# A change to a kernel

A Trainium2 kernel in raw Bass. Each change is traced through the code before it is run; then its result is given, and at the end why.

## The inputs

From the reference program:

~~~python
D_MODEL = 1024
BATCH = 1
SEQ = 4096
DEPTH = 1
DEC_BATCH = 8
DEC_SEQ = 8
PAST_LEN = 1024
PAGE_SIZE = 128
HEAD_DIM = 64
ROT_DIM = HEAD_DIM // 4
ROPE_THETA = 500000.0
EPS = 1e-6
A_HEADS = 6
A_KV_HEADS = 2
DILATED_PATTERNS = ((128, 1), (512, 4), (2048, 16))
WIN_MAX = max(w for w, _ in DILATED_PATTERNS)
B_HEADS = 6
B_KV_HEADS = 2
IDX_HEADS = 8
IDX_DIM = 64
TOPK_MAX = 256
Q_BLOCK = 128
C_HEADS = 4
MEM_LEN = 256
A_Q = A_HEADS * HEAD_DIM
A_KV = A_KV_HEADS * HEAD_DIM
B_Q = B_HEADS * HEAD_DIM
B_KV = B_KV_HEADS * HEAD_DIM
C_Q = C_HEADS * HEAD_DIM
MIX_WIDTH = A_Q + B_Q + C_Q
SPLIT_SIZES = (A_Q, A_KV, A_KV, A_Q, B_Q, B_KV, B_KV, IDX_HEADS * IDX_DIM, IDX_DIM, IDX_HEADS, B_Q, C_Q, C_Q)
SPLIT_POINTS = tuple(int(v) for v in np.cumsum(SPLIT_SIZES)[:-1])
IN_WIDTH = sum(SPLIT_SIZES)
kernel_name = 'hymba_dilated_dsa_memory_step'
_drawn_inputs = setup_inputs
def setup_inputs(seed: int = 0) -> dict:
    key = jax.random.key(seed)
    ks = jax.random.split(key, 20)
    f32 = jnp.float32
    n_pages = PAST_LEN // PAGE_SIZE
    n_phys = (DEC_BATCH * n_pages * 5) // 4
    lw = min(WIN_MAX, PAST_LEN)
    nrm = lambda k, shape, scale=1.0: jax.random.normal(k, shape, f32) * scale
    page_table = jax.random.permutation(ks[10], n_phys)[: DEC_BATCH * n_pages].reshape(DEC_BATCH, n_pages).astype(jnp.int32)
    return {
        'x_prompt': nrm(ks[0], (BATCH, SEQ, D_MODEL)),
        'x_sample': nrm(ks[1], (DEC_BATCH, DEC_SEQ, D_MODEL)),
        'mem_prompt': nrm(ks[2], (BATCH, MEM_LEN, D_MODEL)),
        'cache_win_k': nrm(ks[3], (DEPTH, DEC_BATCH, lw, A_KV_HEADS, HEAD_DIM)),
        'cache_win_v': nrm(ks[4], (DEPTH, DEC_BATCH, lw, A_KV_HEADS, HEAD_DIM)),
        'cache_dsa_k': nrm(ks[5], (DEPTH, n_phys, PAGE_SIZE, B_KV_HEADS, HEAD_DIM)),
        'cache_dsa_v': nrm(ks[6], (DEPTH, n_phys, PAGE_SIZE, B_KV_HEADS, HEAD_DIM)),
        'cache_idx_k': nrm(ks[7], (DEPTH, n_phys, PAGE_SIZE, IDX_DIM)),
        'cache_mem_k': nrm(ks[8], (DEPTH, DEC_BATCH, MEM_LEN, C_HEADS, HEAD_DIM)),
        'cache_mem_v': nrm(ks[9], (DEPTH, DEC_BATCH, MEM_LEN, C_HEADS, HEAD_DIM)),
        'page_table': page_table,
        'g_in': 1.0 + nrm(ks[11], (DEPTH, D_MODEL), 0.01),
        'w_in': nrm(ks[12], (DEPTH, D_MODEL, IN_WIDTH), D_MODEL ** -0.5),
        'w_out': nrm(ks[13], (DEPTH, MIX_WIDTH, D_MODEL), MIX_WIDTH ** -0.5),
        'g_mem': 1.0 + nrm(ks[14], (DEPTH, D_MODEL), 0.01),
        'w_mem_kv': nrm(ks[15], (DEPTH, D_MODEL, 2 * C_Q), D_MODEL ** -0.5),
        'g_final': 1.0 + nrm(ks[16], (D_MODEL,), 0.01),
    }
def setup_inputs(seed=0):
    import zlib
    import numpy as np
    out = dict(_drawn_inputs(seed))
    spreads = {}
    factors = {'g_in': 5.516, 'g_mem': 5.765, 'g_final': 5.715}
    for name, (base, spread) in spreads.items():
        noise = np.random.default_rng([zlib.crc32(name.encode()), seed]).standard_normal(out[name].shape)
        drawn = base * np.exp(spread * noise) if base else spread * noise
        out[name] = __import__('jax').numpy.asarray(drawn.astype(out[name].dtype))
    for name, factor in factors.items():
        out[name] = (out[name] * factor).astype(out[name].dtype)
    return out
~~~

## The kernel

This version passes the check below. Parts that the changes do not touch are left out, as marked.

~~~python
from contextlib import ExitStack
import numpy as np
import concourse.bass as bass
from concourse import mybir
F32 = mybir.dt.float32
BF16 = mybir.dt.bfloat16
U16 = mybir.dt.uint16
I32 = mybir.dt.int32
ALU = mybir.AluOpType
ACT = mybir.ActivationFunctionType
AX = mybir.AxisListType
P = 128
# ... lines 13 to 19 left out
PAGE = 128
# ... lines 21 to 24 left out
TOPK = 256
# ... lines 26 to 39 left out
def project_memory(nc, ins, outs, scr):
    with ExitStack() as ctx:
        def sb(name, shape, dt=F32):
            return ctx.enter_context(nc.sbuf_tensor("m_" + name, shape, dt))
        def sem(name):
            return ctx.enter_context(nc.semaphore("m_" + name))
# ... lines 46 to 78 left out
        def _(act):
            act.wait_ge(loaded, 64)
            for t in range(2):
                act.activation(junk[:, t, :], x[:, t, :], ACT.Square, accum_out=ssq[:, t:t + 1]).then_inc(squared, 1)
# ... lines 83 to 89 left out
        def _(dve):
            dve.wait_ge(loaded, 64)
            for k in range(KD):
                dve.tensor_scalar(w[:, k, :], w[:, k, :], g[:, k:k + 1], None, ALU.mult).then_inc(w_scaled, 1)
            dve.wait_ge(squared, 2)
            dve.tensor_scalar(ms[:, :], ssq[:, :], 1.0 / D, EPS, ALU.mult, ALU.add).then_inc(mean_done, 1)
# ... lines 96 to 123 left out
def project_tokens(nc, ins, outs, scr):
    NLAST = NT // 2
    with ExitStack() as ctx:
        def sb(name, shape, dt=F32):
            return ctx.enter_context(nc.sbuf_tensor("t_" + name, shape, dt))
        def sem(name):
            return ctx.enter_context(nc.semaphore("t_" + name))
# ... lines 131 to 159 left out
        def heads(p, a, n, b=None):
# ... lines 161 to 165 left out
        def _(sp):
# ... lines 167 to 190 left out
            def step(u, p, t, ahead):
# ... lines 192 to 204 left out
            step(0, 0, 0, 2)
            step(0, 1, 1, 3)
            with sp.Fori(1, NLAST - 1) as u:
                step(u, 0, 2 * u, 2 * u + 2)
                step(u, 1, 2 * u + 1, 2 * u + 3)
            u = NLAST - 1
            step(u, 0, 2 * u, "sample")
            step(u, 1, 2 * u + 1, None)
# ... lines 213 to 218 left out
        def _(act):
            def square(u, p):
                act.wait_ge(x_in[p], 16 * (u + 1))
                act.activation(junk[:, :], x[:, p, :], ACT.Square, accum_out=ssq[:, p:p + 1]).then_inc(squared, 1)
# ... lines 223 to 251 left out
            def step(u, p, start=False, prev=None, ahead=None):
# ... lines 253 to 264 left out
            step(0, 0, start=True, ahead=(0, 1))
            step(0, 1, start=True, prev=(0, 0), ahead=(1, 0))
            with act.Fori(1, NLAST) as u:
                step(u, 0, prev=(u - 1, 1), ahead=(u, 1))
                step(u, 1, prev=(u, 0), ahead=(u + 1, 0))
            step(NLAST, 0, prev=(NLAST - 1, 1))
# ... lines 271 to 273 left out
        def _(dve):
            def mean(u, p):
                dve.wait_ge(squared, 2 * u + p + 1)
                dve.tensor_scalar(ms[:, p:p + 1], ssq[:, p:p + 1], 1.0 / D, EPS, ALU.mult, ALU.add)\
# ... lines 278 to 287 left out
            def rotate(u, p, t):
# ... lines 289 to 292 left out
                for pair, part in ((True, 0), (False, 16)):
                    n = 16 if pair else 9
                    v = heads(p, AQ, 8, BQ) if pair else heads(p, IQ, 9)
                    ta, tb = turned_a[:, part:part + n, :], turned_b[:, part:part + n, :]
# ... lines 297 to 305 left out
                    dve.tensor_tensor(ta, v, trig(0, 16), ALU.mult)
                    dve.tensor_tensor(cut(tb, 0, 8), cut(v, 8, 16), trig(16, 24), ALU.mult)
                    last = dve.tensor_tensor(cut(tb, 8, 16), cut(v, 0, 8), trig(24, 32), ALU.mult)
                    last.then_inc(rope_step, 1)
                dve.wait_ge(rope_step, 2 * (2 * u + p + 1))
                dve.tensor_tensor(heads(p, AQ, 8, BQ), turned_a[:, 0:16, :].rearrange("q (s h) d -> q s h d", s=2),
                                  turned_b[:, 0:16, :].rearrange("q (s h) d -> q s h d", s=2), ALU.add)
                dve.tensor_tensor(heads(p, IQ, 9), turned_a[:, 16:25, :], turned_b[:, 16:25, :], ALU.add)
                dve.tensor_scalar(z[:, p, IW:IW + 8], z[:, p, IW:IW + 8], IDX_SCALE, None, ALU.mult)\
# ... lines 315 to 323 left out
            def gates(u, p):
                dve.wait_ge(exp_done, 3 * (2 * u + p + 1))
                dve.tensor_scalar(sig[:, :], sig[:, :], 1.0, None, ALU.add).then_inc(gate_step, 1)
# ... lines 327 to 329 left out
                for s, (a, n) in zip((0, 384, 768), ((AG, 384), (BG, 384), (CG, 256))):
                    last = dve.tensor_tensor(z[:, p, a:a + n], z[:, p, a:a + n], sig[:, s:s + n], ALU.mult)
                last.then_inc(gated, 1)
            def step(prev=None, prev_t=None, ahead=None, start=False, x_start=False):
# ... lines 334 to 349 left out
            for k in range(KD):
                dve.tensor_scalar(w[:, k, :], w[:, k, :], g[:, k:k + 1], None, ALU.mult).then_inc(w_scaled, 1)
            step(ahead=(0, 1), x_start=True)
            step(prev=(0, 0), prev_t=0, ahead=(1, 0), start=True)
            step(prev=(0, 1), prev_t=1, ahead=(1, 1), start=True)
            with dve.Fori(1, NLAST - 1) as u:
                step(prev=(u, 0), prev_t=2 * u, ahead=(u + 1, 0))
                step(prev=(u, 1), prev_t=2 * u + 1, ahead=(u + 1, 1))
            u = NLAST - 1
            step(prev=(u, 0), prev_t=2 * u, ahead=(u + 1, 0))
            step(prev=(u, 1), prev_t=2 * u + 1)
            step(prev=(NLAST, 0), prev_t=NT)
# ... lines 362 to 366 left out
                    if k % 4 == 0 and not start:
                        pe.wait_ge(xT_ready, 2 * (2 * u + p) + k // 4 - 1)
                    mm = pe.transpose(xp[k // 4][:, k % 4, :], x[:, p, k * P:(k + 1) * P], ident[:, :])
                    if k % 4 == 3:
                        mm.then_inc(x_turned, 1)
            def turn_z(u, p, start=False):
                pe.wait_ge(roped, 2 * u + p + 1)
                pe.wait_ge(pairs_packed, 4 * (2 * u + p + 1))
                cols = [z[:, p, IQ + P * i:IQ + P * (i + 1)] for i in range(4)]
                cols += [packed[:, p, i, :] for i in range(6)]
                cols += [z[:, p, CQ + P * i:CQ + P * (i + 1)] for i in range(2)]
                cols += [z[:, p, AK:AK + P], z[:, p, BK:BK + P], packed[:, p, 6, :]]
                for i, c in enumerate(cols):
                    if i % 4 == 0 and not (start and i < 8):
                        pe.wait_ge(qT_ready, 4 * (2 * u + p) + i // 4 - 1)
                    mm = pe.transpose(tp[i // 4 % 2][:, i % 4, :], c, ident[:, :])
                    if i % 4 == 3 or i == T_N - 1:
                        mm.then_inc(z_turned, 1)
            def tile(u, p, prev=None, ahead=None, start=False, prev_start=False):
                pe.wait_ge(xT_ready, 2 * (2 * u + p) + 2)
                for c, (a, n) in enumerate(ZCHUNKS):
                    if c == 2 and prev:
                        turn_z(*prev, start=prev_start)
                    if c == 5 and ahead:
                        turn_x(*ahead)
                    if not (start and c < 2):
                        pe.wait_ge(z_out, NZ * (2 * u + p) + c - 1)
                    for k in range(KD):
                        mm = pe.matmul(zp[(NZ * p + c) % 2][:, 0:n], xT[:, p, k, :], w[:, k, a:a + n],
                                       start=(k == 0), stop=(k == KD - 1))
                    mm.then_inc(z_ready, 1)
            pe.wait_ge(const_in, 48)
            turn_x(0, 0, start=True)
            pe.wait_ge(w_scaled, KD)
            tile(0, 0, ahead=(0, 1), start=True)
            tile(0, 1, prev=(0, 0), ahead=(1, 0), prev_start=True)
            with pe.Fori(1, NLAST) as u:
                tile(u, 0, prev=(u - 1, 1), ahead=(u, 1))
                tile(u, 1, prev=(u, 0), ahead=(u + 1, 0))
            tile(NLAST, 0, prev=(NLAST - 1, 1))
            turn_z(NLAST, 0)
class Tally:
    def __init__(self, sem, credit, per, tiles):
        self.sem, self.credit, self.per = sem, credit, per
        self.base = [credit + sum(p * n for p, n in zip(per[:g], tiles[:g])) for g in range(len(per))]
    def at(self, g, j, k):
        if isinstance(j, int):
            return self.base[g] + j * self.per[g] + k
        return j * self.per[g] + (self.base[g] + k)
class Attend:
    def __init__(self, kind, head, chunks):
        self.kind, self.head, self.chunks = kind, head, chunks
        if kind == "C":
            self.slot, self.half, self.out = T_CQ + head // 2, head % 2, (12 + head) * HD
        else:
            self.slot, self.half = (T_AQ if kind == "A" else T_BQ) + head % 3, head // 3
            self.out = (head if kind == "A" else 6 + head) * HD
def spans(lo, hi):
    return [(c, min(512, hi - c)) for c in range(lo, hi, 512)]
class Group:
    def __init__(self, tiles, idx, b_chunks, a_chunks, kinds):
        self.tiles, self.idx = tiles, idx
        self.width = sum(w for _, w in idx)
        order = (0, 3, 1, 4, 2, 5)
        self.heads = []
        if "B" in kinds:
            self.heads += [Attend("B", h, b_chunks) for h in order]
        self.n_b = len(self.heads)
        a_heads = [Attend("A", h, a_chunks) for h in order] if "A" in kinds else []
        c_heads = [Attend("C", h, [(0, MEM)]) for h in range(4)] if "C" in kinds else []
        while a_heads or c_heads:
            self.heads += a_heads[:1] + c_heads[:1]
            a_heads, c_heads = a_heads[1:], c_heads[1:]
        self.n_idx = 8 * len(idx)
        self.first = [0]
        for a in self.heads:
            self.first.append(self.first[-1] + len(a.chunks))
        self.n_att = self.first[-1]
# ... lines 445 to 455 stand in the diff
    WB = max([sum(w for _, w in a.chunks) for g in groups for a in g.heads if a.kind == "B"] + [W])
    SW = max(sum(w for _, w in a.chunks) for g in groups for a in g.heads)
    topk = any(a.kind == "B" for g in groups for a in g.heads)
    lastw = io["causal_width"]
    ptw = R if nseq == 1 else nseq * (R // nseq * (nseq + 1))
    with ExitStack() as ctx:
        def sb(name, shape, dt=F32):
            return ctx.enter_context(nc.sbuf_tensor(f"{tag}_{name}", shape, dt))
        def tally(name, credit, per):
            return Tally(ctx.enter_context(nc.semaphore(f"{tag}_{name}")), credit, [per(g) for g in groups], tiles)
        io["open"](ctx, sb)
        ident, q_sb = io["ident"], io["q"]
        S = sb("S", [R, 2, SW])
        PT = sb("PT", [P, 2, 4, ptw])
        o_sb = sb("o", [R, D])
        mc = sb("mc", [R, 2, 8])
        mjunk = sb("mjunk", [R, 2, 8])
        negm = sb("negm", [R, 2])
        lsum = sb("lsum", [R, 2])
        linv = sb("linv", [R, 2])
        zero_bias = sb("zero_bias", [R, MEM])
        if topk:
            X = sb("X", [R, W])
            relu = sb("relu", [R, 4, 512])
            Y = sb("Y", [R, W])
            GE = Y[:, :].bitcast(BF16)[:, 0:W]
            GT = Y[:, :].bitcast(BF16)[:, W:2 * W]
# ... lines 483 to 488 stand in the diff
            top8 = sb("top8", [R, 8])
            pick = sb("pick", [R, 8])
        SC = [ctx.enter_context(nc.psum_tensor(f"{tag}_SC{i}", [P, 512], F32)) for i in range(4)]
        TP = [ctx.enter_context(nc.psum_tensor(f"{tag}_TP{i}", [P, 4, R], F32)) for i in range(2)]
        OP = [ctx.enter_context(nc.psum_tensor(f"{tag}_OP{i}", [P, 512], F32)) for i in range(2)]
        n_heads = lambda g: len(g.heads)
        n_att = lambda g: g.n_att
        s_ready = tally("s_ready", 1, lambda g: g.s_all)
        relu_ready = tally("relu_ready", 1, lambda g: g.n_idx)
        idx_added = tally("idx_added", 4, lambda g: g.n_idx)
        s_biased = tally("s_biased", 1, n_att)
        max_ready = tally("max_ready", 1, n_heads)
        exp_done = tally("exp_done", 1, n_heads)
        p_turned = tally("p_turned", 1, n_att)
        pT_ready = tally("pT_ready", 2, n_att)
        pv_done = tally("pv_done", 2, n_att)
        inv_ready = tally("inv_ready", 1, n_heads)
        o_out = tally("o_out", 2, n_heads)
        step = tally("step", 1, lambda g: LINKS if g.idx else 0)
        q_in = tally("q_in", 16, lambda g: 32 if g.idx else 0)
        ac_in = tally("ac_in", 16, lambda g: 64 if g.n_att > g.first[g.n_b] else 0)
        b_in = tally("b_in", 16, lambda g: 32 if g.n_b else 0)
        bias_in = tally("bias_in", 16, lambda g: 16 if g.n_a else 0)
        causal_in = tally("causal_in", 16, lambda g: 16 if g.idx else 0)
        iw_in = tally("iw_in", 16, lambda g: 16 if g.idx else 0)
        o_stored = tally("o_stored", 16, lambda g: 32 if g.n_att > g.first[g.n_b] else 0)
        ob_stored = tally("ob_stored", 16, lambda g: 16 if g.n_b else 0)
        const_in = ctx.enter_context(nc.semaphore(f"{tag}_const_in"))
        keys_in = [ctx.enter_context(nc.semaphore(f"{tag}_keys_in{g}")) for g in range(len(groups) // 2 if io["n_keys"] else 0)]
        set_up = ctx.enter_context(nc.semaphore(f"{tag}_set_up"))
        passed = ctx.enter_context(nc.semaphore(f"{tag}_passed"))
        copied = ctx.enter_context(nc.semaphore(f"{tag}_copied"))
        sems = dict(s_ready=s_ready, s_biased=s_biased, idx_added=idx_added, step=step, q_in=q_in, ac_in=ac_in,
                    b_in=b_in, bias_in=bias_in, causal_in=causal_in, iw_in=iw_in, o_stored=o_stored, ob_stored=ob_stored, o_out=o_out,
                    const_in=const_in, keys_in=keys_in, copied=copied, passed=passed, set_up=set_up)
        block = ctx.enter_context(nc.Block())
        def wait(eng, t, g, j, k):
            eng.wait_ge(t.sem, t.at(g, j, k))
        def index_items(G):
            return [(2 * h2 + half, c0, w) for h2 in range(4) for c0, w in G.idx for half in range(2)]
        def over_tiles(eng, g, body):
            if groups[g].tiles == 1:
                body(g, 0)
# ... lines 532 to 537 stand in the diff
                      inv_ready, o_out, step, q_in, ac_in, b_in, bias_in, causal_in, iw_in, o_stored, ob_stored):
                pool.sem_inc(t.sem, t.credit)
            pool.memset(zero_bias[:, :], 0.0).then_inc(set_up, 1)
            if nseq > 1:
                pool.memset(PT[:, :, :, :], 0.0).then_inc(set_up, 1)
            else:
                pool.memset(q_sb[:, :, :], 0.0).then_inc(set_up, 1)
        @block.sync
        def _(sp):
            if topk:
                sp.dma_start(pow2[:, :], io["pow2"][0:R, :]).then_inc(const_in, 16)
                sp.dma_start(ranks[:, :], io["ranks"][0:R, :]).then_inc(const_in, 16)
            else:
                sp.sem_inc(const_in, 32)
            io["sync"](sp, sems, o_sb)
        @block.tensor
        def _(pe):
            def bank_free(g, j, n):
                G = groups[g]
                m = n - 4
                if m < 0:
                    wait(pe, s_biased, g, j, 0)
                    if not groups[g - 1].heads:
                        wait(pe, relu_ready, g, j, 0)
                elif m < G.n_idx:
                    wait(pe, relu_ready, g, j, m + 1)
                else:
                    wait(pe, s_biased, g, j, m - G.n_idx + 1)
            def scores(kind, slot, half, c0, w, bank):
                for n in range(nseq):
                    mm = pe.matmul(bank[0:R, 0:w], io["query"](kind, slot, half, n), io["key"](kind, slot, half, n, c0, w),
                                   start=(n == 0), stop=(n == nseq - 1))
                mm.then_inc(s_ready.sem, 1)
            def head_scores(g, j, a):
                G = groups[g]
                A = G.heads[a]
                if a == G.n_b:
                    wait(pe, ac_in, g, j, 64)
                if a == 0 and G.n_b:
                    wait(pe, b_in, g, j, 32)
                for i, (c0, w) in enumerate(A.chunks):
                    n = G.n_idx + G.first[a] + i
                    bank_free(g, j, n)
                    scores(A.kind, A.slot, A.half, c0, w, SC[n % 4])
            def values(g, j, a, i):
                G = groups[g]
                A = G.heads[a]
                n = G.first[a] + i
                c0, w = A.chunks[i]
                if i == 0:
                    wait(pe, o_out, g, j, a - 1)
                wait(pe, pT_ready, g, j, n + 1)
                last_chunk = i == len(A.chunks) - 1
                for b in range(w // P):
                    for q in range(nseq):
                        lhs = PT[:, n % 2, b, q * R:(q + 1) * R] if nseq > 1 else PT[:, n % 2, b, :]
                        mm = pe.matmul(OP[a % 2][0:R, 0:HD], lhs, io["value"](A, q, c0 // P + b),
                                       start=(i == 0 and b == 0 and q == 0),
                                       stop=(last_chunk and b == w // P - 1 and q == nseq - 1))
                mm.then_inc(pv_done.sem, 1)
            def head_values(g, j, a):
                G = groups[g]
                A = G.heads[a]
                wait(pe, exp_done, g, j, a + 1)
                for i, (c0, w) in enumerate(A.chunks):
                    n = G.first[a] + i
                    wait(pe, pT_ready, g, j, n - 1)
                    s0 = c0 - A.chunks[0][0]
                    for b in range(w // P):
                        mm = pe.transpose(TP[n % 2][:, b, :], S[:, a % 2, s0 + b * P:s0 + (b + 1) * P],
                                          ident[0:R, 0:R])
                    mm.then_inc(p_turned.sem, 1)
# ... lines 610 to 615 stand in the diff
                    wait(pe, q_in, g, j, 32)
                    for n, (h, c0, w) in enumerate(index_items(G)):
                        bank_free(g, j, n)
# ... lines 619 to 628 stand in the diff
                if io["n_keys"] and g % 2 == 0 and g < len(groups) - 1:
                    pe.wait_ge(keys_in[g // 2], io["n_keys"])
                over_tiles(pe, g, tile)
        @block.scalar
        def _(act):
            def head(g, j, a):
                G = groups[g]
                A = G.heads[a]
                n_cols = sum(w for _, w in A.chunks)
                wait(act, max_ready, g, j, a + 1)
                act.activation(S[:, a % 2, 0:n_cols], S[:, a % 2, 0:n_cols], ACT.Exp, bias=negm[:, a % 2:a % 2 + 1],
                               accum_out=lsum[:, a % 2:a % 2 + 1]).then_inc(exp_done.sem, 1)
                for i, (c0, w) in enumerate(A.chunks):
                    n = G.first[a] + i
                    wait(act, pv_done, g, j, n - 1)
                    wait(act, p_turned, g, j, n + 1)
                    nb = w // P
                    if nseq == 1:
                        src, dst = TP[n % 2][:, 0:nb, :], PT[:, n % 2, 0:nb, :]
                    else:
                        src = TP[n % 2][:, 0:nb, :].rearrange("p b (n t) -> p b n t", n=nseq)
                        dst = PT[:, n % 2, 0:nb, :].rearrange("p b (n x) -> p b n x", n=nseq)[:, :, :, 0:R // nseq]
                    act.activation(dst, src, ACT.Copy).then_inc(pT_ready.sem, 1)
            def out(g, j, a):
                A = groups[g].heads[a]
                if a == 0 and groups[g].n_b:
                    wait(act, ob_stored, g, j, 0)
                if a == groups[g].n_b:
                    wait(act, o_stored, g, j, 0)
                wait(act, pv_done, g, j, groups[g].first[a + 1])
                wait(act, inv_ready, g, j, a + 1)
                act.activation(o_sb[:, A.out:A.out + HD], OP[a % 2][0:R, 0:HD], ACT.Copy,
                               scale=linv[:, a % 2:a % 2 + 1]).then_inc(o_out.sem, 1)
            def tile(g, j):
                G = groups[g]
                for n, (h, c0, w) in enumerate(index_items(G)):
                    wait(act, idx_added, g, j, n - 3)
                    wait(act, s_ready, g, j, n + 1)
                    act.activation(relu[:, n % 4, 0:w], SC[n % 4][0:R, 0:w], ACT.Relu).then_inc(relu_ready.sem, 1)
                for a in range(len(G.heads)):
                    head(g, j, a)
                    if a:
                        out(g, j, a - 1)
                if G.heads:
                    out(g, j, len(G.heads) - 1)
            for g in range(len(groups)):
                over_tiles(act, g, tile)
        @block.vector
# ... lines 677 to 683 stand in the diff
                base = A.chunks[0][0]
                if a == G.n_b:
                    wait(dve, bias_in, g, j, 16)
                for i, (c0, w) in enumerate(A.chunks):
                    n = G.first[a] + i
                    if i == 0:
                        wait(dve, p_turned, g, j, G.first[a - 1] if a >= 2 else 0)
                    wait(dve, s_ready, g, j, G.n_idx + n + 1)
                    dve.sem_inc(passed, 1)
                    bias = {"A": io["biasA"], "B": biasB if topk else None, "C": zero_bias}[A.kind]
                    dve.tensor_tensor_reduce(S[:, a % 2, c0 - base:c0 - base + w], SC[(G.n_idx + n) % 4][0:R, 0:w],
                                             bias[:, c0 - base:c0 - base + w], SCALE, FAR, ALU.add, ALU.max,
                                             mc[:, a % 2, i:i + 1]).then_inc(s_biased.sem, 1)
                wait(dve, s_biased, g, j, G.first[a + 1])
                k = len(A.chunks)
                dve.tensor_scalar(mjunk[:, a % 2, 0:k], mc[:, a % 2, 0:k], -1.0, None, ALU.mult, ALU.min,
                                  accum_out=negm[:, a % 2:a % 2 + 1]).then_inc(max_ready.sem, 1)
            def inverse(g, j, a):
                wait(dve, exp_done, g, j, a + 1)
                if a >= 2:
                    wait(dve, o_out, g, j, a - 1)
                else:
                    wait(dve, o_out, g, j, 0)
                dve.reciprocal(linv[:, a % 2:a % 2 + 1], lsum[:, a % 2:a % 2 + 1]).then_inc(inv_ready.sem, 1)
            def tile(g, j):
                G = groups[g]
                nb, L = len(G.idx), G.width
                lk = [0]
                def link(ins):
                    lk[0] += 1
                    ins.then_inc(step.sem, 1)
                    wait(dve, step, g, j, lk[0])
                def index_scores():
                    wait(dve, iw_in, g, j, 16)
                    last = {}
                    for n, (h, c0, w) in enumerate(index_items(G)):
                        x, r = X[:, c0:c0 + w], relu[:, n % 4, 0:w]
                        wait(dve, relu_ready, g, j, n + 1)
                        if c0 not in last:
                            dve.tensor_scalar(x, r, io["iw"][:, 0:1], None, ALU.mult).then_inc(idx_added.sem, 1)
                        else:
                            wait(dve, idx_added, g, j, last[c0] + 1)
                            dve.scalar_tensor_tensor(x, r, io["iw"][:, h:h + 1], x, ALU.mult, ALU.add)\
                                .then_inc(idx_added.sem, 1)
                        last[c0] = n
                    wait(dve, idx_added, g, j, G.n_idx)
                def bracket():
                    link(dve.tensor_reduce(c(RMIN), X[:, 0:L], AX.X, ALU.min))
                    wait(dve, causal_in, g, j, 16)
                    link(dve.tensor_tensor(X[:, L - lastw:L], X[:, L - lastw:L], io["causal"], ALU.add))
                    link(dve.tensor_reduce(c(RMAX), X[:, 0:L], AX.X, ALU.max))
                    link(dve.tensor_tensor(c(RANGE), c(RMAX), c(RMIN), ALU.subtract))
# ... lines 736 to 742 stand in the diff
                        link(dve.tensor_scalar(GE[:, 0:L], X[:, 0:L], c(MID), None, ALU.is_ge, ALU.add,
                                               accum_out=c(CNT)))
# ... lines 745 to 762 stand in the diff
                    link(dve.tensor_tensor(c(KTH), c(KTH), c(FEW), ALU.mult))
                    dve.scalar_tensor_tensor(c(CUT), c(HI), c(MANY), c(KTH), ALU.mult, ALU.add)
                    link(dve.scalar_tensor_tensor(c(FLOOR), c(LO), c(MANY), c(KTH), ALU.mult, ALU.add))
                def rank_equals():
                    dve.tensor_scalar(GT[:, 0:L], X[:, 0:L], c(CUT), None, ALU.is_gt, ALU.add, accum_out=c(C2))
                    link(dve.tensor_scalar(GE[:, 0:L], X[:, 0:L], c(FLOOR), None, ALU.is_ge))
                    link(dve.tensor_scalar(c(REST), c(C2), -1.0, float(TOPK), ALU.mult, ALU.add))
                    link(dve.tensor_tensor_scan(rank[:, 0:L], GE[:, 0:L], GT[:, 0:L], 0.0, ALU.add, ALU.subtract))
                def make_bias():
                    link(dve.scalar_tensor_tensor(biasB[:, 0:L], rank[:, 0:L], c(REST), GT[:, 0:L],
                                                  ALU.is_le, ALU.max))
                    link(dve.tensor_tensor(biasB[:, 0:L], biasB[:, 0:L], GE[:, 0:L], ALU.mult))
                    link(dve.tensor_scalar(biasB[:, 0:L], biasB[:, 0:L], 1.0, -NEG, ALU.subtract, ALU.mult))
                    link(dve.tensor_tensor(biasB[:, L - lastw:L], biasB[:, L - lastw:L], io["causal"], ALU.add))
                    assert lk[0] == LINKS, lk
                if nb:
# ... lines 779 to 798 stand in the diff
            dve.wait_ge(set_up, 2)
            for g in range(len(groups)):
                over_tiles(dve, g, tile)
def attend_prompt(nc, ins, outs, scr):
    NG, TG = NT // 4, 4
    upto = lambda g: spans(0, 512 * (g + 1))
    window = lambda g: spans(512 * max(0, g - 4), 512 * (g + 1))
    groups = []
    for g in range(NG):
        groups.append(Group(1, upto(g), upto(g - 1), window(g), "ABC" if g else "AC"))
        groups.append(Group(TG - 1, upto(g), upto(g), window(g), "ABC"))
    groups.append(Group(1, [], upto(NG - 1), [], "B"))
    t = {}
    S0 = WINDOW + 3 * P
    def opened(ctx, sb):
        for name, shape in (("akT", [P, SEQ]), ("bkT", [P, SEQ]), ("ikT", [P, SEQ]), ("av", [P, NT, P]),
                            ("bv", [P, NT, P]), ("ckT", [P, 2, MEM]), ("cv", [P, 2, MEM]), ("ident", [P, P]),
                            ("q", [P, 24, P]), ("iw", [P, 8]), ("biasA", [P, 5 * 512]), ("causal", [P, 512])):
            t[name] = sb(name, shape)
        io.update(ident=t["ident"], q=t["q"], biasA=t["biasA"], causal=t["causal"][:, :], iw=t["iw"])
    def key(kind, slot, half, n, c0, w):
        if kind == "C":
            return t["ckT"][:, slot - T_CQ, c0:c0 + w]
        return t[{"I": "ikT", "A": "akT", "B": "bkT"}[kind]][:, c0:c0 + w]
    def value(A, n, blk):
        if A.kind == "C":
            return t["cv"][:, blk, A.head * HD:(A.head + 1) * HD]
        return t["av" if A.kind == "A" else "bv"][:, blk, A.half * HD:(A.half + 1) * HD]
    def sync(sp, sems, o_sb):
        qkT = scr["qkT"]
        def load(which, g, j):
            rows = bass.ts(TG * g + j, P)
            def queries(lo, hi, sem):
                for half in range(2):
                    sp.dma_start(t["q"][HD * half:HD * half + HD, 2 * lo + half:2 * hi:2, :],
                                 qkT[bass.ds((TG * g + j) * P + HD * half, HD), lo * P:hi * P]
                                 .rearrange("p (s c) -> p s c", c=P)).then_inc(sems[sem].sem, 16)
            if which == "q":
                queries(T_IQ, T_AQ, "q_in")
            elif which == "iw":
                sp.dma_start(t["iw"][:, :], scr["iw"][rows, :]).then_inc(sems["iw_in"].sem, 16)
            elif which == "b":
                queries(T_BQ, T_CQ, "b_in")
            elif which == "ac":
                queries(T_AQ, T_BQ, "ac_in")
                queries(T_CQ, T_AK, "ac_in")
            elif which == "bias":
                n = 512 * min(g + 1, 5)
                off = S0 - (512 * min(g, 4) + j * P)
                sp.dma_start(t["biasA"][:, 0:n], ins["window"][:, bass.ds(off, n)]).then_inc(sems["bias_in"].sem, 16)
            elif which == "causal":
                sp.dma_start(t["causal"][:, :], ins["causal"][bass.ts(j, P), :]).then_inc(sems["causal_in"].sem, 16)
        def wait(name, g, j, k):
            sp.wait_ge(sems[name].sem, sems[name].at(g, j, k))
        def tile(s, j, four, jt, nxt):
            G = groups[s]
            if nxt:
                wait("s_ready", s, j, G.n_idx)
                load("q", *nxt)
                wait("idx_added", s, j, G.n_idx)
                load("iw", *nxt)
            if G.idx:
                if G.n_b:
                    wait("s_ready", s, j, G.s_b)
                load("b", four, jt)
            if G.n_b:
                wait("o_out", s, j, G.n_b)
                sp.dma_start(scr["o"][bass.ts(TG * four + jt - 1, P), 384:768], o_sb[:, 384:768])\
                    .then_inc(sems["ob_stored"].sem, 16)
            if nxt:
                wait("s_biased", s, j, G.n_a)
                sp.sem_inc(sems["passed"], 1)
                load("bias", *nxt)
                wait("s_ready", s, j, G.s_all)
                load("ac", *nxt)
            if G.idx:
                wait("o_out", s, j, len(G.heads))
                for a, b in ((0, 384), (768, 1024)):
                    sp.dma_start(scr["o"][bass.ts(TG * four + jt, P), a:b], o_sb[:, a:b])\
                        .then_inc(sems["o_stored"].sem, 16)
            if nxt:
                wait("step", s, j, LINKS)
# ... lines 881 to 915 left out
def attend_sampled(nc, ins, outs, scr, tag, kinds):
    R, KEYS = NDEC, PAST + P
# ... lines 918 to 922 left out
    with ExitStack() as ctx:
        def sb(name, shape, dt=F32):
            return ctx.enter_context(nc.sbuf_tensor(f"{tag}k_{name}", shape, dt))
        def sem(name):
            return ctx.enter_context(nc.semaphore(f"{tag}k_{name}"))
# ... lines 928 to 950 left out
        with ExitStack() as inner:
            nat = inner.enter_context(nc.sbuf_tensor(f"{tag}k_nat", [P, PAGES, P], F32))
            nat2 = inner.enter_context(nc.sbuf_tensor(f"{tag}k_nat2", [P, PAGES, P], F32))
            table = inner.enter_context(nc.sbuf_tensor(f"{tag}k_table", [1, NSEQ * PAGES], I32))
            NBANK = 4 if paged else 3
            tr = [inner.enter_context(nc.psum_tensor(f"{tag}k_tr{i}", [P, 512], F32)) for i in range(NBANK)]
            passed, cleared, once_in, table_in, loaded, turned, kT_ready, masked = (
                sem(n) for n in ("passed", "cleared", "once_in", "table_in", "loaded", "turned", "kT_ready", "masked"))
# ... lines 959 to 966 left out
            def _(sp):
# ... lines 968 to 982 left out
                def sequence(n, start):
                    if not start:
                        sp.wait_ge(turned, NBANK * n)
                        sp.sem_inc(passed, 1)
                    if paged:
                        for b in range(PAGES):
                            page = sp.value_load(table[0:1, bass.ds(n * PAGES + b, 1)], min_val=0,
                                                 max_val=ins["cache_idx_k"].shape[0] // PAGE - 1)
# ... lines 991 to 1016 left out
            def _(pe):
                def sequence(n, start):
                    pe.wait_ge(loaded, LOADS * (n + 1))
                    for i in range(4 * NBANK):
# ... lines 1021 to 1024 left out
                        elif paged:
# ... lines 1026 to 1047 left out
        def sync(sp, sems, o_sb):
            for name in ("q_in", "b_in") if paged else ("ac_in",):
                sp.sem_inc(sems[name].sem, 64)
# ... lines 1051 to 1056 left out
            sp.wait_ge(sems["o_out"].sem, sems["o_out"].at(last, 0, len(groups[last].heads)))
# ... lines 1058 to 1062 left out
        io.update(key=key, value=value, sync=sync)
        attend(nc, tag, R, NSEQ, groups, io)
def project_out(nc, ins, outs, scr):
    NLAST = NT // 2
    with ExitStack() as ctx:
        def sb(name, shape, dt=F32):
            return ctx.enter_context(nc.sbuf_tensor("f_" + name, shape, dt))
        def sem(name):
            return ctx.enter_context(nc.semaphore("f_" + name))
# ... lines 1072 to 1131 left out
        def _(dve):
            def mix(u, p, start):
                dve.wait_ge(t_in[p], 48 * (u + 1))
                dve.tensor_tensor(o[:, p, :], o[:, p, :], gate[:, p, :], ALU.mult).then_inc(mixed, 1)
# ... lines 1136 to 1140 left out
            def residual(u, p, start):
                for i in range(2):
# ... lines 1143 to 1145 left out
                    dve.tensor_tensor(h[:, p, i * 512:(i + 1) * 512], zp[2 * p + i][:, :],
                                      x[:, p, i * 512:(i + 1) * 512], ALU.add).then_inc(h_ready, 1)
                dve.wait_ge(squared, 2 * u + p + 1)
                dve.tensor_scalar(ms[:, p:p + 1], ssq[:, p:p + 1], 1.0 / D, EPS, ALU.mult, ALU.add)\
# ... lines 1150 to 1153 left out
                dve.tensor_tensor(y[:, p, :], y[:, p, :], gf[:, :], ALU.mult).then_inc(y_ready, 1)
# ... lines 1155 to 1167 left out
        def _(act):
            def norm(u, p, start):
                act.wait_ge(h_ready, 4 * u + 2 * p + 2)
                act.activation(junk[:, :], h[:, p, :], ACT.Square, accum_out=ssq[:, p:p + 1]).then_inc(squared, 1)
# ... lines 1172 to 1212 left out
def shape_tables():
# ... lines 1214 to 1229 left out
    pow2 = np.tile(2.0 ** -np.arange(ROUNDS + 1), (P, 1)).astype(f)
# ... lines 1231 to 1249 left out
def kernel(**inputs):
# ... lines 1251 to 1266 left out
    for name, a in given.items():
        a = _np.ascontiguousarray(a)
        arrays[f"in_{name}"] = a
        ins[name] = nc.dram_tensor(f"in_{name}", a.shape, _mybir.dt.from_np(a.dtype), kind="ExternalInput").ap()
# ... lines 1271 to 1278 left out
~~~

## The check

Each version is built for the chip and then run in the instruction-level simulator with its race detector on. The run must end, and the outputs must be finite and agree with the reference within bounds. A version can fail by a data race, a semaphore race, a deadlock, NaN or inf, wrong values, a read of memory that it has not written, or a refusal by the build. The simulator fills memory that was never written with NaN and refuses most reads of bytes that still belong to an earlier tile. The race detector takes semaphore waits and drains, with what follows from them, as order. Queue order serves between TensorE's matmuls and transposes, except in the row-tile case below; on another engine it does not order a compute instruction's write after an earlier compute instruction's read, whatever the distance. It also counts as data races, when nothing orders them, two engines on one PSUM bank and 32-partition quadrant, reads included; two matmuls from different row tiles of one tiling mode into one bank and quadrant; and two Pool instructions in which different Q7 cores both read or both write the same 16 partitions, the cores being counted from each operand's start partition. A wait on an engine's compute instruction covers its earlier compute instructions. Most reads of SBUF or PSUM bytes last written under another tensor's name are refused, padding included.

## Change 1, to the kernel above

~~~diff
--- before.py
+++ after.py
@@ -445,11 +445,14 @@
         self.s_all = self.n_idx + self.n_att
         self.n_a = max([self.first[i + 1] for i, a in enumerate(self.heads) if a.kind == "A"], default=0)
         self.s_b = self.n_idx + self.first[self.n_b]
+        self.tail = max(self.n_b, len(self.heads) - 5)
     def part(self, a, lo, hi, n):
         at = lambda k: n * (self.first[k] - self.first[lo]) // (self.first[hi] - self.first[lo])
         return (at(a), at(a + 1)) if lo <= a < hi else (0, 0)
-ROUNDS = 24
-LINKS = 6 + 3 * ROUNDS + 17
+FEW_ROUNDS, ROUNDS = 12, 24
+ASKED = 6 + 3 * FEW_ROUNDS + 4
+MORE = 1 + 3 * (ROUNDS - FEW_ROUNDS) + 4
+LINKS = ASKED + 2 + MORE + 14
 def attend(nc, tag, R, nseq, groups, io):
     tiles = [g.tiles for g in groups]
     W = max([g.width for g in groups] + [512])
@@ -483,6 +486,7 @@
             rank = sb("rank", [R, W], U16)
             biasB = sb("biasB", [R, WB], BF16)
             col = sb("col", [R, 24])
+            undone = sb("undone", [1, 1], I32)
             wtab = sb("wtab", [R, ROUNDS + 1])
             pow2 = sb("pow2", [R, ROUNDS + 1])
             ranks = sb("ranks", [R, 8])
@@ -532,6 +536,7 @@
             else:
                 with eng.Fori(0, groups[g].tiles) as j:
                     body(g, j)
+        RMIN, RMAX, RANGE, MID, MARGIN, CNT, STEP, HI, LO, KTH, RK, FEW, MANY, T1, CUT, C2, REST, FLOOR = range(18)
         @block.gpsimd
         def _(pool):
             for t in (s_ready, relu_ready, idx_added, s_biased, max_ready, exp_done, p_turned, pT_ready, pv_done,
@@ -610,6 +615,10 @@
                     if i:
                         values(g, j, a, i - 1)
                 values(g, j, a, len(A.chunks) - 1)
+            def count_undone(g, j):
+                wait(pe, step, g, j, ASKED)
+                pe.matmul(OP[0][0:1, 256:257], col[:, MANY:MANY + 1], col[:, MANY:MANY + 1], start=True, stop=True)\
+                    .then_inc(step.sem, 1)
             def tile(g, j):
                 G = groups[g]
                 if G.n_idx:
@@ -619,10 +628,14 @@
                         scores("I", T_IQ + h // 2, h % 2, c0, w, SC[n % 4])
                 if G.heads:
                     head_scores(g, j, 0)
+                elif G.idx:
+                    count_undone(g, j)
                 for a in range(len(G.heads)):
                     if a + 1 < len(G.heads):
                         head_scores(g, j, a + 1)
                     head_values(g, j, a)
+                    if G.idx and a == G.tail:
+                        count_undone(g, j)
             pe.wait_ge(const_in, io["n_const"])
             pe.wait_ge(set_up, io["n_set_up"])
             for g in range(len(groups)):
@@ -677,7 +690,6 @@
         def _(dve):
             def c(i):
                 return col[:, i:i + 1]
-            RMIN, RMAX, RANGE, MID, MARGIN, CNT, STEP, HI, LO, KTH, RK, FEW, MANY, T1, CUT, C2, REST, FLOOR, BIG = range(19)
             def head(g, j, a):
                 G = groups[g]
                 A = G.heads[a]
@@ -736,7 +748,9 @@
                     dve.tensor_scalar(wtab[:, :], pow2[:, :], c(RANGE), None, ALU.mult)
                     dve.scalar_tensor_tensor(c(T1), c(RMIN), -1.0, c(RMAX), ALU.mult, ALU.max)
                     link(dve.scalar_tensor_tensor(c(MID), c(RANGE), 0.5, c(RMIN), ALU.mult, ALU.add))
-                    link(dve.scalar_tensor_tensor(c(MARGIN), c(T1), 2.0 ** -21, wtab[:, ROUNDS:ROUNDS + 1],
+                    margin(FEW_ROUNDS)
+                def margin(n):
+                    link(dve.scalar_tensor_tensor(c(MARGIN), c(T1), 2.0 ** -21, wtab[:, n:n + 1],
                                                   ALU.mult, ALU.add))
                 def rounds(k0, k1):
                     for k in range(k0, k1):
@@ -745,18 +759,34 @@
                         link(dve.tensor_scalar(c(STEP), c(CNT), float(TOPK), 0.5, ALU.is_ge, ALU.subtract))
                         link(dve.scalar_tensor_tensor(c(MID), c(STEP), wtab[:, k + 1:k + 2], c(MID),
                                                       ALU.mult, ALU.add))
-                def find_value():
+                def count_above():
                     dve.tensor_tensor(c(HI), c(MID), c(MARGIN), ALU.add)
                     link(dve.tensor_tensor(c(LO), c(MID), c(MARGIN), ALU.subtract))
+                    link(dve.tensor_scalar(GT[:, 0:L], X[:, 0:L], c(HI), None, ALU.is_gt, ALU.add, accum_out=c(CNT)))
+                    link(dve.tensor_scalar(c(RK), c(CNT), -1.0, float(TOPK), ALU.mult, ALU.add))
+                    link(dve.tensor_scalar(c(MANY), c(RK), 8.0, None, ALU.is_gt))
+                def go_on():
+                    assert lk[0] == ASKED, lk
+                    lk[0] += 1
+                    wait(dve, step, g, j, lk[0])
+                    dve.sem_inc(passed, 1)
+                    link(dve.tensor_copy(undone[:, :], OP[0][0:1, 256:257]))
+                    dve.sem_inc(passed, 1)
+                    more = dve.value_load(undone[0:1, 0:1], min_val=0, max_val=R)
+                    with dve.If(more > 0):
+                        margin(ROUNDS)
+                        rounds(FEW_ROUNDS, ROUNDS)
+                        count_above()
+                        dve.sem_inc(passed, 1)
+                    with dve.Else():
+                        dve.sem_inc(step.sem, MORE)
+                    wait(dve, step, g, j, lk[0])
+                def find_value():
                     link(dve.tensor_scalar(Y[:, 0:L], X[:, 0:L], c(HI), FAR, ALU.is_gt, ALU.mult))
                     link(dve.tensor_tensor(Y[:, 0:L], Y[:, 0:L], X[:, 0:L], ALU.add))
                     dve.sem_inc(passed, 1)
                     link(dve.max(top8[:, :], Y[:, 0:L]))
-                def find_rank():
-                    link(dve.tensor_scalar(GT[:, 0:L], X[:, 0:L], c(HI), None, ALU.is_gt, ALU.add, accum_out=c(CNT)))
-                    link(dve.tensor_scalar(c(RK), c(CNT), -1.0, float(TOPK), ALU.mult, ALU.add))
                     dve.tensor_scalar(c(FEW), c(RK), 8.0, None, ALU.is_le)
-                    dve.tensor_scalar(c(MANY), c(RK), 8.0, None, ALU.is_gt)
                     link(dve.tensor_scalar(pick[:, :], ranks[:, :], c(RK), None, ALU.is_equal))
                     link(dve.tensor_tensor_reduce(pick[:, :], pick[:, :], top8[:, :], 1.0, 0.0, ALU.mult, ALU.add,
                                                   c(KTH)))
@@ -779,20 +809,20 @@
                     index_scores()
                     bracket()
                 n_heads = len(G.heads)
-                tail = 0 if n_heads == 0 else max(G.n_b, n_heads - 4)
-                ends = (find_value, find_rank, rank_equals, make_bias)
+                tail = G.tail
+                ends = (count_above, go_on, find_value, rank_equals, make_bias)
                 for a in range(n_heads):
                     head(g, j, a)
                     if a:
                         inverse(g, j, a - 1)
                     if nb and a < tail:
-                        rounds(*G.part(a, 0, tail, ROUNDS))
+                        rounds(*G.part(a, 0, tail, FEW_ROUNDS))
                     elif nb:
                         ends[a - tail]()
                 if n_heads:
                     inverse(g, j, n_heads - 1)
                 elif nb:
-                    rounds(0, ROUNDS)
+                    rounds(0, FEW_ROUNDS)
                     for end in ends:
                         end()
             dve.wait_ge(const_in, io["n_const"])
~~~

### Trace

1. The diff, hunk by hunk.
- Hunk 1: adds `G.tail = max(n_b, len(heads) - 5)`. `ASKED` = 6+36+4 = 46, `MORE` = 1+36+4 = 41, `LINKS` = 46+2+41+14 = 103, the per-tile count of `step`.
- Hunk 2: SBUF `undone` [1,1] I32.
- Hunk 3: the column names move up and `BIG` goes.
- Hunks 4, 5: `count_undone` on PE waits `step` at 46, reads `col[:, MANY]`, writes `OP[0][0:1, 256:257]`, increments `step`. It is issued after `head_values(tail)`, or alone in a group without heads.
- Hunk 6: the old names are removed.
- Hunk 7: `margin(n)`; `bracket` calls `margin(12)`.
- Hunk 8: `count_above`, `go_on` (DVE read of `OP[0]`, `value_load`, If/Else), `find_value` merged with `find_rank`.
- Hunk 9: five ends, 12 rounds spread over heads below `tail`.

2. Do the links add up? `bracket`: RMIN, causal, RMAX, RANGE, MID, MARGIN = 6. Twelve rounds = 36. `count_above`: LO, GT/CNT, RK, MANY = 4. Total 46 = `ASKED`. `go_on`: PE increment 47, copy 48, the If body 1+36+4 = 41, reaching 89; Else adds 41. Afterwards: old ends were 17 = find_value 4 + find_rank 6 (CNT, RK, pick, KTH reduce, KTH mult, FLOOR) + 3... recount: rank_equals has 3 links, make_bias 4, so 4+6+3+4 = 17. The new `find_value` has Y, Y, max, pick, KTH, KTH, FLOOR = 7, and 7+3+4 = 14. 89+14 = 103 = `LINKS`.

3. Do all five ends run? Group 0 ("AC"): 10 heads, n_b = 0, tail = 5, ends at a = 5..9. "ABC" groups: 16 heads, n_b = 6, tail = 11, ends at a = 11..15. The last group has `idx` empty, so neither side runs the new code. The sampled groups are built in lines left out.

4. Deadlock between PE and DVE? PE waits 46 after `head_values(tail)`. DVE reaches 46 in `count_above` at a = tail, after `head(tail)` and `inverse(tail-1)`, which need `p_turned` of head tail-2, scores of head tail, `exp_done` of head tail-1 and `o_out` of head tail-3. All precede on PE. `go_on` runs at a = tail+1 after `head(tail+1)` (scores issued before `head_values(tail)`) and `inverse(tail)`. `head_values(tail)` needs `o_out` of head tail-2, which needs `inverse(tail-2)`, done earlier. No cycle forms.

5. The PE write into the bank of `OP[0]`. `OP[0]` is [128, 512] fp32, one 2 KiB bank; columns 0:64 and column 256 share it, and partition 0 lies in quadrant 0. The Trainium skill, "PSUM — Partial Sum Buffer", states that two engines on one bank and quadrant collide even at disjoint columns, reads against reads included. In both groups tail is odd (5, 11), so head tail accumulates in `OP[1]` and head tail-1 in `OP[0]`. ACT reads `OP[0][0:R, 0:HD]` in `out(tail-1)`, issued after `head(tail)` on ACT.
Group 0, j = 0: PE before the count matmul has waited `o_out` at a-1 = 4 in `values(5, 0)`, which covers `out(0..3)`. `out(4)` raises `o_out` to 5. PE also waited `pT_ready` at n+1 for the last chunk of head 5, the last ACT instruction before `out(4)`, which does not cover the later one. The remaining wait is `step` at 46, from DVE.

6. Does `step` 46 carry `out(4)`? DVE's waits before `count_above` at a = 5: `head(5)` waits `p_turned` and `s_ready` (PE), `inverse(4)` waits `exp_done` at 5 and, with a = 4, `wait(dve, o_out, g, j, a - 1)` = 3, covering `out(0..2)`. Nothing reaches `out(4)`. In the other direction, `out(4)` waits `pv_done` at `first[5]` (head 4 values) and `inv_ready` at 5; neither follows the count matmul. The PE write at column 256 and the ACT read of columns 0:64 of the same bank, quadrant 0, have no order either way. Both are released by the last `pT_ready` of head 5, so they also lie close in time. For "ABC" groups the pair is the count matmul against `out(10)`: PE has `o_out` 10, `out(10)` makes 11.

7. The DVE read of `OP[0][0:1, 256:257]` in `go_on`, at a = 6 in group 0. It follows the count matmul through `step` 47. Against ACT `out(4)`: `inverse(5)` waits `exp_done` at 6 and `o_out` at 4, covering `out(3)` only, so DVE read and ACT read of one bank are unordered too. Against PE `values(6, 0)`, which writes `OP[0][0:R, 0:HD]` with `start=True`: PE waits `exp_done` at 7, which follows `max_ready` from DVE `head(6)`, issued before `go_on`; it waits `o_out` at 5, which follows `inverse(4)`. PE never waits `step` 48. A third unordered pair on the bank results.

8. Accumulation bits. The count matmul with `start=True` clears the bits of the bank in quadrant 0. Head 4's group in `OP[0]` is complete, and head 6 opens with `start=True`. The data in columns 0:64 are untouched, so values are unharmed.

9. Operands. lhsT and rhs are fp32 [R,1] in SBUF at partition 0, output [1,1] fp32 in PSUM: the sum of squares of 0/1 flags, at most R. `col[:, MANY]` is written by the 46th link before PE reads it. Its rewrite inside If follows 47, attached to the matmul. `undone` is written by the linked copy before `value_load`; the copy goes fp32 to I32 with an SBUF destination. On the builder's handling of `If` within `Fori`, the Trainium skill does not say.

10. Values and DVE neighbours. GT aliases Y; `count_above` writes GT, and Y is overwritten later behind links, with CNT already taken. When RK ≤ 8 on every row, the RK-th largest below HI comes from `top8` regardless of round count; otherwise 12 more rounds restore the old bracket. RK ≥ 1 holds since HI lies above the 256th value. Else's `sem_inc` follows the wait at 48, and SP's wait at 103 follows the last link.

11. Weighing. Counts, ordering and values close. The bank of `OP[0]` is left with three unordered pairs in the prompt attention: PE count matmul against ACT `out(tail-1)`, DVE copy against that same `out`, and DVE copy against `values(tail+1)`. The first is structural, arises in group 0 on its first tile and on every tile after. A build refusal of the control flow is possible but not shown by any printed line. The forecast is a PSUM bank data race.

Verdict before the run: it fails with a data race (chance of passing: 5 in 100).

### Result

The version failed with a data race.

~~~text
PsumBankConflict: PSUM bank conflict (core 0): PE WRITE(p_OP0) and the earlier Activation READ(p_OP0) both use PSUM bank 6, partitions 0-31, and nothing orders them: the earlier instruction is Activation instruction #558 and engine PE is only synchronized with Activation instructions through #557.
Prior Instruction I-16896 : ACT Activation wait:S[p_inv_ready]>=6 out=[dt.float32@p_o_set+64:[[1024, 128], [1, 64]]] in=[dt.float32@p_OP0_set:[[512, 128], [1, 64]], 0, dt.float32@p_linv_set:[[2, 128], [1, 1]], 0] func=ActivationFunctionType.Copy  update:S[p_o_out]++1
Current Instruction I-3243 :  PE Matmult wait:S[p_step]>=47 out=[dt.float32@p_OP0_set+256:[[512, 1], [1, 1]]] in=[dt.float32@p_col_set+12:[[24, 128], [1, 1]], dt.float32@p_col_set+12:[[24, 128], [1, 1]]] start_tensor_calc=True stop_tensor_calc=True tile_size=(128, 32) tile_position=(0, 0)  update:S[p_step]++1
~~~

## Trying a fix

Step 6 found this pair: `inv_ready` at 6 is `out(4)` in group 0, Activation #558, and PE at `p_step` 47 is covered through #557. `count_undone` needs `o_out` at the group's `tail`, which orders the DVE copy too; step 7's pair with `values(tail+1, 0)` needs a wait.

~~~diff
--- before.py
+++ after.py
@@ -592,4 +592,6 @@
                 if i == 0:
                     wait(pe, o_out, g, j, a - 1)
+                    if G.idx and a == G.tail + 1:
+                        wait(pe, step, g, j, ASKED + 2)
                 wait(pe, pT_ready, g, j, n + 1)
                 last_chunk = i == len(A.chunks) - 1
@@ -617,4 +619,5 @@
                 values(g, j, a, len(A.chunks) - 1)
             def count_undone(g, j):
+                wait(pe, o_out, g, j, groups[g].tail)
                 wait(pe, step, g, j, ASKED)
                 pe.matmul(OP[0][0:1, 256:257], col[:, MANY:MANY + 1], col[:, MANY:MANY + 1], start=True, stop=True)\
~~~

`o_out` at `tail` needs `inverse(tail-1)`, issued before `count_above`, so no cycle forms; without heads it asks only for earlier groups. `step` at 48 needs only the count matmul, already issued, and then holds head tail+1 back from `OP[0]`. Later increments of `step` follow the copy's wait. What remains is the first real run of the `If` and `Else` paths, the `value_load` and the shorter search, which the collision may have hidden. Chance of passing: 82 in 100.

The patched version passed the check.

With the two waits the reported pair is gone and the check finds no other fault; by the code it is the `o_out` wait that orders that pair. The patched version was not run on a chip. The sentence that `step` at 48 needs only the count matmul is too narrow: DVE issues `head(tail+1)` and `inverse(tail)` before `go_on`, so 48 stands behind their waits too. From PE those ask, directly or through ACT, only for work that it has issued before `values(tail+1, 0)`, so there is still no cycle. It cures the fault without excess order: `values(tail+1, 0)` already waited `o_out` at `tail`, and that wait now comes earlier for PE. PE gives up running ahead of `out(tail-1)` and of the DVE copy. Neither hunk was tested alone, so the run does not prove the `ASKED + 2` wait needed.

## Why change 1 failed

The deciding rule comes from the Trainium skill, "PSUM — Partial Sum Buffer": two engines on one bank and quadrant collide even at disjoint columns. Before the change, `wait(pe, o_out, g, j, a - 1)` in `values` guarded every PE write to `OP`; the new matmul had no such wait.

A chip would be harmed too whenever the two accesses overlap in time (not run): the skill reports `PSUM_COLLISION` and mostly wrong data for colliding readers.

The trace in hindsight. The forecast was right. Steps 5 and 6 decided it. Step 6 goes too far where it says that the last `pT_ready` of head 5 releases both accesses: the count matmul also waits for `step` at 46 and `out(4)` for `inv_ready` at 5, so that closeness in time is not shown. The missing order does not depend on it. Step 11 says that the pair arises on every tile after the first, but the last group has no `idx` and issues no count matmul, as step 3 implies. The recount in step 2 holds: `rank_equals` has 3 links and `make_bias` 4, and `find_value` with `find_rank` had 10 (10+3+4 = 17, now 7+3+4 = 14), so 103 stands. The sampled groups of step 3 stand in lines left out, so the trace left them unchecked. The DVE pairs of step 7 were not reported; the patched version orders both, the one with `out(tail-1)` through the count matmul and the one with `values(tail+1, 0)` through `ASKED + 2`. The build accepted `If` inside `Fori`, which settles the doubt of steps 9 and 11.

To carry over. When a change borrows spare columns of a PSUM tile that other engines already use, check every access by another engine to that bank and quadrant for order against the new write and the new read, in both directions; disjoint columns give no protection.
